# A change to a kernel

A Trainium2 kernel in Tile. Each change is traced through the code before it is run; then its result is given, and at the end why.

## The inputs

From the reference program:

~~~python
D_MODEL = 1024
BATCH = 1
SEQ = 1024
DEPTH = 1
HEAD_DIM = 64
ATTN_HEADS = 8
ATTN_WIDTH = ATTN_HEADS * HEAD_DIM
ROPE_DIM = HEAD_DIM // 4
ROPE_THETA = 500000.0
DILATED_PATTERNS = ((128, 1), (512, 4), (2048, 16))
HG_HEADS = 4
HG_EXPAND = 128
HG_VDIM = 128
HG_KDIM = HG_HEADS * HG_EXPAND
HG_WIDTH = HG_HEADS * HG_VDIM
HG_CHUNK = 64
MIX_WIDTH = ATTN_WIDTH + HG_WIDTH
IN_SIZES = (ATTN_WIDTH, ATTN_WIDTH, ATTN_WIDTH, HG_KDIM, HG_KDIM, HG_WIDTH, HG_WIDTH)
IN_COLS = sum(IN_SIZES)
D_FF = 2816
EPS = 1e-6
NEG_INF = -1e30
kernel_name = 'hymba_longnet_hgrn2_macaron_block'
_drawn_inputs = setup_inputs
def setup_inputs(seed: int = 0) -> dict:
    key = jax.random.key(seed)
    ks = jax.random.split(key, 20)
    f32 = jnp.float32
    def nrm(k, shape, fan_in):
        return jax.random.normal(k, shape, f32) * (fan_in ** -0.5)
    def gain(k, shape):
        return 1.0 + 0.02 * jax.random.normal(k, shape, f32)
    return {
        'x': jax.random.normal(ks[0], (BATCH, SEQ, D_MODEL), f32),
        'ffn1_norm': gain(ks[1], (DEPTH, D_MODEL)),
        'ffn1_w1': nrm(ks[2], (DEPTH, D_MODEL, D_FF), D_MODEL),
        'ffn1_w3': nrm(ks[3], (DEPTH, D_MODEL, D_FF), D_MODEL),
        'ffn1_w2': nrm(ks[4], (DEPTH, D_FF, D_MODEL), D_FF),
        'mix_norm': gain(ks[5], (DEPTH, D_MODEL)),
        'w_in': nrm(ks[6], (DEPTH, D_MODEL, IN_COLS), D_MODEL),
        'q_norm': gain(ks[7], (DEPTH, HEAD_DIM)),
        'k_norm': gain(ks[8], (DEPTH, HEAD_DIM)),
        'hg_lb_logits': 0.1 * jax.random.normal(ks[9], (DEPTH + 1, HG_KDIM), f32),
        'hg_out_norm': gain(ks[10], (DEPTH, HG_VDIM)),
        'w_out': nrm(ks[11], (DEPTH, MIX_WIDTH, D_MODEL), MIX_WIDTH),
        'ffn2_norm': gain(ks[12], (DEPTH, D_MODEL)),
        'ffn2_w1': nrm(ks[13], (DEPTH, D_MODEL, D_FF), D_MODEL),
        'ffn2_w3': nrm(ks[14], (DEPTH, D_MODEL, D_FF), D_MODEL),
        'ffn2_w2': nrm(ks[15], (DEPTH, D_FF, D_MODEL), D_FF),
    }
def setup_inputs(seed=0):
    import zlib
    import numpy as np
    out = dict(_drawn_inputs(seed))
    spreads = {}
    factors = {'ffn1_norm': 5.018,
     'mix_norm': 3.17,
     'q_norm': 8.0,
     'k_norm': 8.0,
     'hg_out_norm': 6.46,
     'ffn2_norm': 7.812}
    for name, (base, spread) in spreads.items():
        noise = np.random.default_rng([zlib.crc32(name.encode()), seed]).standard_normal(out[name].shape)
        drawn = base * np.exp(spread * noise) if base else spread * noise
        out[name] = __import__('jax').numpy.asarray(drawn.astype(out[name].dtype))
    for name, factor in factors.items():
        out[name] = (out[name] * factor).astype(out[name].dtype)
    return out
~~~

## The kernel

This version passes the check below. Lines that stand in the diff are not repeated here, as marked.

~~~python
from contextlib import ExitStack
import numpy as np
import concourse.bass as bass
import concourse.tile as tile
from concourse import mybir
from concourse.masks import make_identity
from concourse._compat import with_exitstack
F32 = mybir.dt.float32
F32R = mybir.dt.float32r
I32 = mybir.dt.int32
BF16 = mybir.dt.bfloat16
AF = mybir.ActivationFunctionType
ALU = mybir.AluOpType
AX = mybir.AxisListType
PSUM = bass.MemoryType.PSUM
DRAM = bass.MemoryType.DRAM
P = 128
S = 1024
D = 1024
FF = 2816
NT = S // P
KT = D // P
FT = FF // P
HD = 64
# ... lines 25 to 30 stand in the diff
EPS = 1e-6
BIG = 1e30
PATTERNS = ((128, 1), (512, 4), (2048, 16))
@with_exitstack
def hymba_kernel(ctx: ExitStack, tc: tile.TileContext, a, out, stop=None):
    nc = tc.nc
    mm = nc.tensor.matmul
    cst = ctx.enter_context(tc.tile_pool(name="cst", bufs=1))
    ident = cst.tile([P, P], F32, name="ident")
    make_identity(nc, ident)
    nhalf = cst.tile([P, 8], F32, name="nhalf")
    nc.vector.memset(nhalf, -0.5)
    eps_t = cst.tile([P, 1], F32, name="eps_t")
    nc.vector.memset(eps_t, EPS)
    dram = ctx.enter_context(tc.tile_pool(name="dram", bufs=1, space=DRAM))
    xs = [[dram.tile([P, D], F32, name=f"xs{i}_{t}") for t in range(NT)] for i in range(2)]
    gd = [[[dram.tile([P, 512], F32, name=f"gd{i}_{f}_{j}") for j in range(2)] for f in range(FT)] for i in range(2)]
    def pool(name, bufs=1, st=ctx, **kw):
        return st.enter_context(tc.tile_pool(name=name, bufs=bufs, reuse_waits="tile", **kw))
    def split(rhi, rlo, src, eng=None):
        nc.scalar.copy(rhi, src)
# ... lines 52 to 58 stand in the diff
        ms = wk.tile([P, 1], F32, tag="ms", name=f"ms{t}", bufs=2)
# ... lines 60 to 67 stand in the diff
        for g in range(2):
            pt = ps.tile([P, 4, P], F32, tag=tag, name=f"pt{t}_{g}", bufs=bufs)
            for k in range(4):
                nc.tensor.transpose(pt[:, k, :], xn[:, (4 * g + k) * P:(4 * g + k + 1) * P], ident)
            res.append(pt)
        return res
    def load_gain(name, wk):
        g = wk.tile([P, D], F32, tag="gain", name=f"gain_{name}")
        nc.scalar.dma_start(g, a[name])
        return g
    def token_side(t, xn, cb, wk, ps, tag, bufs):
        s = t % 4
        def unit(c, j):
            return cb[:, s, 2 * c + j, :]
        def val(c, j):
            return unit(c, j).bitcast(F32)
        def tmp(n):
            return wk.tile([P, 512], F32, tag="tmp", name=f"{n}_{t}", bufs=4)
        p1, p2 = [flat(p) for p in transposed(t, xn, ps, tag, bufs)]
        if t < 4:
            split(unit(0, 0), unit(0, 1), p1)
            split(unit(1, 0), unit(1, 1), p2)
            return
        t1, t2, t3, t4 = (tmp(f"t{i}") for i in range(4))
        nc.vector.tensor_sub(t1, p1, val(0, 0))
        nc.gpsimd.tensor_sub(t1, t1, val(0, 1))
        x12 = t3
        nc.scalar.copy(x12, p1)
        nc.vector.tensor_sub(t3, p2, x12)
# ... lines 97 to 116 stand in the diff
            for k in range(4):
                ks = slice(k * P, k * P + P)
# ... lines 119 to 125 stand in the diff
                nc.scalar.activation(res, ap, AF.Silu)
                gates[fp, r, c] = res
# ... lines 128 to 138 stand in the diff
            first[fp, wi] = bank, c1
            return a12, bank
# ... lines 141 to 157 stand in the diff
            if a12 is not None:
                early2(fp, wi, *a12)
            product(bb, parts(s3), 5, False)
            nc.vector.tensor_add(u3, flat(bb), c1)
            product(bc, parts(s1), 3, True)
            nc.vector.tensor_add(u3, flat(bc), u3)
            out(fp, wi, 1, 1, u3, u3)
            product(bb, parts(a22), 6, False)
            nc.vector.tensor_add(c1, flat(bb), c1)
            out(fp, wi, 1, 0, c1, c1)
# ... lines 168 to 226 stand in the diff
        g2 = load_gain("mix_norm", wk)
        def done1(t, py):
            x_t = wk.tile([P, D], F32, tag="xo", name=f"xo{t}", bufs=4)
            nc.scalar.dma_start(x_t, a["x"][t])
            for hf in range(2):
# ... lines 232 to 247 stand in the diff
    nc.vector.tensor_scalar(gn[:, 0:2, :], gn[:, 0:2, :], -(HD ** -0.5), None, op0=ALU.mult)
    rope = mp.tile([P, NT, 2, 16], F32, name="rope")
    nc.scalar.dma_start(rope, a["rope"])
    maskn = mp.tile([P, S], F32, name="maskn")
    nc.scalar.dma_start(maskn, a["maskn"])
    tril = mp.tile([P, P], I32, name="tril")
    nc.scalar.dma_start(tril, a["tril"])
    ones = mp.tile([P, P], F32, name="ones")
    nc.vector.memset(ones, 1.0)
    won = mp.tile([P, 1], F32, name="won")
    nc.scalar.dma_start(won, a["hg_out_norm"])
    lg = mp.tile([P, 2, HG], F32, name="lg")
    nc.scalar.dma_start(lg, a["hg_lb"])
    lb = mp.tile([P, 2, HG], F32, name="lb")
    lm = mp.tile([P, HG], F32, name="lm")
    nc.vector.tensor_tensor(lm, lg[:, 0, :], lg[:, 1, :], op=ALU.max)
    for i in range(2):
        nc.vector.tensor_sub(lg[:, i, :], lg[:, i, :], lm)
    nc.scalar.activation(lg, lg, AF.Exp)
    nc.vector.tensor_add(lm, lg[:, 0, :], lg[:, 1, :])
# ... lines 268 to 276 stand in the diff
            nc.gpsimd.memset(b, 0.0)
        fst = hp.tile([P, S], F32, name="fst", bufs=1)
        nc.gpsimd.memset(fst, 0.0)
        zero = hp.tile([P, P], F32, name="zero", bufs=1)
        nc.gpsimd.memset(zero, 0.0)
        def project(j):
            u = [ps.tile([P, 512], F32, tag="pj", name=f"pj{j}_{h}", bufs=3) for h in range(2)]
            w = []
            for c in range(2):
                raw = ww.tile([P, 4, P], F32, tag="raw", name=f"hraw{j}_{c}", bufs=3)
                nc.sync.dma_start(raw, a["w_hg"][j, :, 4 * c:4 * c + 4, :])
                w.append(ww.tile([P, 2, 4, P], F32R, tag="w", name=f"hw{j}_{c}", bufs=4))
                split(w[c][:, 0], w[c][:, 1], raw)
            for h in range(2):
                for k in range(KT):
                    for wj, r in ((0, hH), (0, hL), (1, hH)):
# ... lines 293 to 330 stand in the diff
            kt = hp.tile([P, NT, P], F32, tag="kt", name=f"kt{h}")
            for src, dst in ((vt, v), (ke, kt)):
                for g in range(2):
                    pt = ps.tile([P, 4, P], F32, tag="m", name=f"hpt{h}_{g}", bufs=3)
                    for k in range(4):
                        c = 4 * g + k
                        nc.tensor.transpose(pt[:, k, :], src[:, c * P:(c + 1) * P], ident)
                    nc.scalar.copy(dst[:, 4 * g:4 * g + 4, :], pt)
            ug = project(4 * h + 3)
            for c in range(2):
                nc.scalar.activation(mixR[:, h, c * 512:c * 512 + 512], ug[c], AF.Silu)
            state = zero
            for half in range(2):
                R = ps.tile([P, 4, P], F32, tag="R", name=f"R{h}_{half}")
                for q in range(4):
                    t = 4 * half + q
                    tsl = slice(t * P, (t + 1) * P)
                    am = attm[nat % 3]
                    nat += 1
                    pa = ps.tile([P, P], F32, tag="m", name=f"pa{h}_{t}", bufs=3)
                    mm(pa, kd[:, tsl], qd[:, tsl], start=True, stop=True)
                    nc.vector.copy_predicated(am, tril, pa)
                    mm(R[:, q, :], v[:, t, :], am, start=True, stop=False, skip_group_check=True)
                    for c in range(2):
                        n = 2 * t + c
                        csl = slice(n * CH, n * CH + CH)
                        rows = slice(c * CH, c * CH + CH)
                        mm(R[:, q, c * CH:c * CH + CH], state, qd[:, csl], start=False, stop=(c == 1),
                           skip_group_check=True)
                        if n < NCH - 1:
                            pu = ps.tile([P, P], F32, tag="m", name=f"pu{h}_{n}", bufs=3)
                            mm(pu, kt[rows, t, :], v[rows, t, :], start=True, stop=True)
                            ns = hp.tile([P, P], F32, tag="st", name=f"st{h}_{n}", bufs=3)
                            nc.vector.scalar_tensor_tensor(ns, state, fl[:, n:n + 1], pu, op0=ALU.mult, op1=ALU.add)
                            state = ns
                sq = hp.tile([P, 512], F32, tag="sq", name=f"sq{h}_{half}", bufs=1)
                nc.scalar.activation(sq, R, AF.Square)
                pss = ps.tile([P, 512], F32, tag="m", name=f"pss{h}_{half}", bufs=3)
                mm(pss, ones, sq, start=True, stop=True)
                rs = hp.tile([P, 512], F32, tag="rs", name=f"rs{h}_{half}", bufs=1)
                nc.scalar.activation(rs, pss, AF.Sqrt, scale=1.0 / P, bias=eps_t)
                nc.vector.reciprocal(rs, rs)
                nc.vector.tensor_mul(rs, R.rearrange("p a b -> p (a b)"), rs)
# ... lines 374 to 380 stand in the diff
            for k in range(0, KT, 2):
                raw = ww.tile([P, 2, 384], F32, tag="raw", name=f"araw{pr}_{k}", bufs=3)
                nc.sync.dma_start(raw, a["w_at"][pr, :, k:k + 2, :])
                w = ww.tile([P, 2, 2, 384], F32R, tag="w", name=f"aw{pr}_{k}", bufs=4)
                split(w[:, 0], w[:, 1], raw)
                wt[pr, k], wt[pr, k + 1] = w[:, :, 0, :], w[:, :, 1, :]
        def stage_a(pr, t):
            tsl = slice(t * P, (t + 1) * P)
            pj = ps.tile([P, 384], F32, tag="pj", name=f"apj{pr}_{t}", bufs=2)
            n = 0
            for k in range(KT):
                w = wt[pr, k]
                for l, j in ((hH, 0), (hH, 1), (hL, 0)):
                    mm(pj, l[:, k, tsl], w[:, j, :], start=(n == 0), stop=(n == 3 * KT - 1))
                    n += 1
                if k < KT - 1:
                    yield
            if t % 4 == 0:
                kk = ap.tile([P, 2, 2, 512], F32R, tag="kk", name=f"kk{pr}_{t}", bufs=3)
                V = ap.tile([P, 4, 2, HD + 1], F32, tag="V", name=f"V{pr}_{t}", bufs=3)
                nc.gpsimd.memset(V[:, :, :, HD:HD + 1], 1.0)
                kv[pr, t // 4] = kk, V
            V = kv[pr, t // 4][1]
            sq = ap.tile([P, 256], F32, tag="sq", name=f"asq{pr}_{t}")
            nc.scalar.activation(sq, pj[:, 0:256], AF.Square)
            qk = ap.tile([P, 4, HD], F32, tag="qk", name=f"qk{pr}_{t}")
            nc.vector.tensor_tensor(qk, pj[:, 0:256].rearrange("p (g d) -> p g d", g=4), gn, op=ALU.mult)
            nc.scalar.copy(V[:, t % 4, :, 0:HD], pj[:, 256:384].rearrange("p (h d) -> p h d", h=2))
            ss = ap.tile([P, 4], F32, tag="ss", name=f"ass{pr}_{t}")
            nc.vector.tensor_reduce(out=ss, in_=sq.rearrange("p (g d) -> p g d", g=4), op=ALU.add, axis=AX.X)
            nc.vector.tensor_scalar(ss, ss, 1.0 / HD, EPS, op0=ALU.mult, op1=ALU.add)
            ra = ap.tile([P, 4, 16], F32, tag="ra", name=f"ra{pr}_{t}")
            rb = ap.tile([P, 4, 16], F32, tag="rb", name=f"rb{pr}_{t}")
            nc.gpsimd.tensor_mul(ra, qk[:, :, 0:16], rope[:, t, 0, :].unsqueeze(1).broadcast_to([P, 4, 16]))
            nc.gpsimd.tensor_mul(rb[:, :, 0:8], qk[:, :, 8:16],
                                 rope[:, t, 1, 0:8].unsqueeze(1).broadcast_to([P, 4, 8]))
            nc.gpsimd.tensor_mul(rb[:, :, 8:16], qk[:, :, 0:8],
                                 rope[:, t, 1, 8:16].unsqueeze(1).broadcast_to([P, 4, 8]))
            nc.gpsimd.tensor_add(qk[:, :, 0:16], ra, rb)
            rst = ap.tile([P, 4], F32, tag="rst", name=f"arst{pr}_{t}")
            nc.gpsimd.tensor_tensor(out=rst, in0=ss, in1=nhalf[:, 0:4], op=ALU.pow)
            qk2 = ap.tile([P, 4, 2, HD], F32, tag="qk2", name=f"qk2{pr}_{t}")
            nc.vector.tensor_tensor(qk2, qk.unsqueeze(2).broadcast_to([P, 4, 2, HD]),
                                    rst.unsqueeze(2).unsqueeze(3).broadcast_to([P, 4, 2, HD]), op=ALU.mult)
            qs[pr, t] = qk2
        def stage_b(pr, t):
            kk = kv[pr, t // 4][0]
            csl = slice((t % 4) * P, (t % 4 + 1) * P)
            qk2 = qs.pop((pr, t))
            pt = ps.tile([P, 4, P], F32, tag="tr", name=f"apt{pr}_{t}")
            for g in range(4):
                nc.tensor.transpose(pt[:, g, :], qk2[:, g, :, :].rearrange("p a d -> p (a d)"), ident)
            qHL = ap.tile([P, 2, P], F32R, tag="qHL", name=f"qHL{pr}_{t}", bufs=3)
            nc.scalar.copy(qHL, pt[:, 0:2, :])
            nc.vector.tensor_sub(qHL[HD:P], pt[HD:P, 0:2, :], qHL[HD:P].bitcast(F32))
            split(kk[:, 0, :, csl], kk[:, 1, :, csl], pt[:, 2:4, :])
            qs[pr, t] = qHL
            yield
        def stage_s(pr, t):
            qHL = qs.pop((pr, t))
            nk = (t + 1) * P
            for h in range(2):
                pr_ = ap.tile([P, S], F32, tag="p", name=f"p{pr}_{t}_{h}", bufs=4)
                nm = ap.tile([P, 2], F32, tag="nm", name=f"nm{pr}_{t}_{h}", bufs=3)
                for c in range(0, nk, 512):
                    w = min(nk - c, 512)
                    sp = ps.tile([P, 512], F32, tag="s", name=f"sp{pr}_{t}_{h}_{c}", bufs=3)
                    kc = kv[pr, c // 512][0]
                    for j in range(2):
                        mm(sp[:, :w], qHL[:, h, :], kc[:, j, h, :w], start=(j == 0), stop=(j == 1))
                    nc.vector.tensor_tensor_reduce(out=pr_[:, c:c + w], in0=sp[:, :w],
                                                   in1=maskn[:, S - nk + c:S - nk + c + w], scale=1.0, scalar=3e38,
                                                   op0=ALU.add, op1=ALU.min, accum_out=nm[:, c // 512:c // 512 + 1])
                if nk > 512:
                    nc.vector.tensor_tensor(nm[:, 0:1], nm[:, 0:1], nm[:, 1:2], op=ALU.min)
                nc.scalar.activation(pr_[:, :nk], pr_[:, :nk], AF.Exp, bias=nm[:, 0:1], scale=-1.0)
                prob[pr, t, h] = pr_
                yield
        def stage_c(pr, t):
            pTs = []
            for h in range(2):
                pr_ = prob.pop((pr, t, h))
                pT = ap.tile([P, NT, P], F32, tag="pT", name=f"pT{pr}_{t}_{h}")
                for j0 in range(0, t + 1, 4):
                    j1 = min(t + 1, j0 + 4)
                    pp = ps.tile([P, 4, P], F32, tag="tr", name=f"pp{pr}_{t}_{h}_{j0}")
                    for j in range(j0, j1):
                        nc.tensor.transpose(pp[:, j - j0, :], pr_[:, j * P:(j + 1) * P], ident)
                    if j0 == 0:
                        nc.vector.tensor_copy(pT[:, j0:j1, :], pp[:, :j1 - j0, :])
                    else:
                        nc.scalar.copy(pT[:, j0:j1, :], pp[:, :j1 - j0, :])
                pTs.append(pT)
                yield
            po = ps.tile([P, 2, HD + 1], F32, tag="o", name=f"po{pr}_{t}", bufs=1)
            for h in range(2):
                for j in range(t + 1):
                    mm(po[:, h, :], pTs[h][:, j, :], kv[pr, j // 4][1][:, j % 4, h, :], start=(j == 0), stop=(j == t))
                if h == 0:
                    yield
            rc = ap.tile([P, 2], F32, tag="rc", name=f"rc{pr}_{t}")
            nc.vector.reciprocal(rc, po[:, :, HD])
            ao = ap.tile([P, 2, HD], F32, tag="ao", name=f"ao{pr}_{t}")
            nc.vector.tensor_tensor(ao, po[:, :, 0:HD], rc.unsqueeze(2).broadcast_to([P, 2, HD]), op=ALU.mult)
            yield
            pt = ps.tile([P, 4, P], F32, tag="tr", name=f"aot{pr}_{t}")
            nc.tensor.transpose(pt[:, 0, :], ao.rearrange("p h d -> p (h d)"), ident)
            nc.scalar.copy(mixA[:, pr, t * P:(t + 1) * P], pt[:, 0, :])
        def go(g, n=1):
            for _ in range(n):
                if g is not None:
                    next(g, None)
        steps = [(pr, t) for pr in range(NPAIR) for t in range(NT)]
        weights(0)
        gc = None
        with tc.manual_schedule(engines=ORDERED):
            for i in range(len(steps) + 4):
                old = gc
                ga = stage_a(*steps[i]) if i < len(steps) else None
                gs = stage_s(*steps[i - 2]) if 2 <= i < len(steps) + 2 else None
                gc = stage_c(*steps[i - 3]) if 3 <= i < len(steps) + 3 else None
                gb = stage_b(*steps[i - 1]) if 1 <= i < len(steps) + 1 else None
                d = dict(a=ga, o=old, s=gs, c=gc, b=gb)
                for g in SEQ:
                    go(d[g])
# ... lines 506 to 559 stand in the diff
            for hf in range(2):
# ... lines 561 to 567 stand in the diff
        r = [w[0].reshape(KT, P, FT, P).transpose(2, 1, 0, 3) for w in (w1, w3)]
        return c(np.stack(r, axis=1))
    def row(v):
        return c(np.broadcast_to(v.reshape(1, -1), (P, v.size)))
    win = i["w_in"][0].reshape(KT, P, 7, 4, P)
    heads = np.stack([win[:, :, s] for s in (4, 3, 5, 6)], axis=3)
    pairs = np.stack([win[:, :, s] for s in (0, 1, 2)], axis=3)
    d = {
        "x": c(i["x"].reshape(NT, P, D)),
        "ffn1_w13": w13(i["ffn1_w1"], i["ffn1_w3"]),
        "ffn2_w13": w13(i["ffn2_w1"], i["ffn2_w3"]),
        "ffn1_w2": c(i["ffn1_w2"].reshape(FT, P, D)),
        "ffn2_w2": c(i["ffn2_w2"].reshape(FT, P, D)),
        "w_hg": c(heads.transpose(2, 3, 1, 0, 4).reshape(16, P, KT, P)),
        "w_at": c(pairs.transpose(2, 1, 0, 3, 4).reshape(NPAIR, P, KT, 384)),
        "w_out": c(i["w_out"].reshape(KT, P, D)),
        "ffn1_norm": row(i["ffn1_norm"]),
        "mix_norm": row(i["mix_norm"]),
        "ffn2_norm": row(i["ffn2_norm"]),
        "q_norm": c(np.broadcast_to(i["q_norm"].reshape(1, 1, HD), (P, 2, HD))),
        "k_norm": c(np.broadcast_to(i["k_norm"].reshape(1, 1, HD), (P, 2, HD))),
        "hg_lb": c(i["hg_lb_logits"].reshape(2, HG, P).transpose(2, 0, 1)),
        "hg_out_norm": c(i["hg_out_norm"].reshape(P, 1)),
    }
    inv = (500000.0 ** (-np.arange(0, 16, 2) / 16)).astype(np.float32)
    ang = (np.arange(S, dtype=np.float32)[:, None] * inv[None, :]).astype(np.float64)
    co, si = np.cos(ang), np.sin(ang)
    tab = np.stack([np.concatenate([co, co], 1), np.concatenate([-si, si], 1)], 1).astype(np.float32)
    d["rope"] = c(tab.reshape(NT, P, 2, 16).transpose(1, 0, 2, 3))
    dist = (S - P) + np.arange(P)[:, None] - np.arange(S)[None, :]
    times = sum(((dist >= 0) & (dist <= w) & (dist % dl == 0)).astype(np.int64) for w, dl in PATTERNS)
    d["maskn"] = np.where(times > 0, -np.log(np.maximum(times, 1)), BIG).astype(np.float32)
    s_, t_ = np.arange(P)[:, None], np.arange(P)[None, :]
    d["tril"] = ((s_ <= t_) & (s_ // CH == t_ // CH)).astype(np.int32)
    return d
def kernel(**inputs):
    import concourse.bacc as bacc
    from concourse.bass_utils import run_bass_kernel_spmd
    arrays = _lay_out({k: np.asarray(v) for k, v in inputs.items()})
    nc = bacc.Bacc("TRN2", target_bir_lowering=False, num_devices=1)
    aps = {
        n: nc.dram_tensor(f"in_{n}", v.shape, mybir.dt.from_np(v.dtype), kind="ExternalInput").ap()
        for n, v in arrays.items()
    }
    out = nc.dram_tensor("out_x", (NT, P, D), F32, kind="ExternalOutput").ap()
    with tile.TileContext(nc) as tc:
        hymba_kernel(tc, aps, out)
    r = run_bass_kernel_spmd(nc, [{f"in_{n}": v for n, v in arrays.items()}], core_ids=[0])
    return r.results[0]["out_x"].reshape(1, S, D)
~~~

## The check

Each version is built for the chip and then run in the instruction-level simulator with its race detector on. The run must end, and the outputs must be finite and agree with the reference within bounds. A version can fail by a data race, a semaphore race, a deadlock, NaN or inf, wrong values, a read of memory that it has not written, or a refusal by the build. The simulator fills memory that was never written with NaN and refuses most reads of bytes that still belong to an earlier tile. Tile gives a tile its slot at its first write; tiles of one tag take their slots in the order in which the code first writes them, while other ready work may be reordered; a deadlock over slots is found when the kernel is built. The race detector takes semaphore waits and drains, with what follows from them, as order. Queue order serves between TensorE's matmuls and transposes, except in the row-tile case below; on another engine it does not order a compute instruction's write after an earlier compute instruction's read, whatever the distance. It also counts as data races, when nothing orders them, two engines on one PSUM bank and 32-partition quadrant, reads included; two matmuls from different row tiles of one tiling mode into one bank and quadrant; and two Pool instructions in which different Q7 cores both read or both write the same 16 partitions, the cores being counted from each operand's start partition. A wait on an engine's compute instruction covers its earlier compute instructions. Most reads of SBUF or PSUM bytes last written under another tensor's name are refused, padding included.

## Change 1, to the kernel above

~~~diff
--- before.py
+++ after.py
@@ -25,6 +25,11 @@
 NPAIR = 4
 HG = 4
 SEQ = "aosacaasacabcaca"
+AHEAD1 = {5: [(1, 0, 0)], 6: [(1, 0, 1), (2, 0, 0)], 7: [(1, 1, 0), (2, 0, 1), (3, 0, 0), (1, 1, 1), (2, 1, 0), (2, 1, 1)]}
+AHEAD2 = {6: [(1, 0, 0)], 7: [(1, 0, 1), (2, 0, 0), (3, 0, 0), (2, 0, 1)]}
+TEng = lambda nc: nc.vector
+XNP = ()
+ORDERED1 = {mybir.EngineType.PE}
 ORDERED = {mybir.EngineType.PE}
 CH = 64
 NCH = S // CH
@@ -52,7 +57,7 @@
         (eng or nc.vector).tensor_sub(rlo, src, rhi.bitcast(F32))
     def flat(x):
         return x.rearrange("p a b -> p (a b)")
-    def normed(t, x_t, gain_bc, wk):
+    def normed(t, x_t, gain_bc, wk, bufs=2, eng=None):
         junk = wk.tile([P, D], BF16, tag="junk", name=f"junk{t}")
         ss = wk.tile([P, 1], F32, tag="ss", name=f"ss{t}", bufs=2)
         nc.scalar.activation(junk, x_t, AF.Square, accum_out=ss)
@@ -60,8 +65,8 @@
         nc.vector.tensor_scalar(ms, ss, 1.0 / D, EPS, op0=ALU.mult, op1=ALU.add)
         rstd = wk.tile([P, 1], F32, tag="rstd", name=f"rstd{t}", bufs=2)
         nc.gpsimd.tensor_tensor(out=rstd, in0=ms, in1=nhalf[:, 0:1], op=ALU.pow)
-        xn = wk.tile([P, D], F32, tag="x", name=f"xn{t}", bufs=2)
-        nc.vector.scalar_tensor_tensor(xn, x_t, rstd, gain_bc, op0=ALU.mult, op1=ALU.mult)
+        xn = wk.tile([P, D], F32, tag="x", name=f"xn{t}", bufs=bufs)
+        (eng or nc.vector).scalar_tensor_tensor(xn, x_t, rstd, gain_bc, op0=ALU.mult, op1=ALU.mult)
         return xn
     def transposed(t, xn, ps, tag, bufs):
         res = []
@@ -97,20 +102,20 @@
         split(unit(2, 0), unit(2, 1), p2)
         nc.vector.tensor_sub(t2, p2, t1)
         split(unit(5, 0), unit(5, 1), t3, nc.gpsimd)
-        split(unit(3, 0), unit(3, 1), t1, nc.gpsimd)
+        split(unit(3, 0), unit(3, 1), t1, TEng(nc))
         split(unit(4, 0), unit(4, 1), t2)
         nc.gpsimd.tensor_sub(t4, val(1, 0), t2)
         nc.gpsimd.tensor_add(t4, t4, val(1, 1))
         split(unit(6, 0), unit(6, 1), t4)
-    def hidden(i, cb, wa, wb, wc, ps, ahead):
+    def hidden(i, cb, wa, wb, wc, ps, nraw=4):
         w13 = a[f"ffn{i + 1}_w13"]
         raws, first, gates = {}, {}, {}
         def load(fp, wi, c):
-            r = wa.tile([P, KT, P], F32, tag="raw", name=f"raw{fp}_{wi}_{c}", bufs=4)
+            r = wa.tile([P, KT, P], F32, tag="raw", name=f"raw{fp}_{wi}_{c}", bufs=nraw)
             nc.sync.dma_start(r, w13[2 * fp + c, wi])
             raws[fp, wi, c] = flat(r[:, 0:4, :]), flat(r[:, 4:8, :])
         def parts(src):
-            w = wa.tile([P, 2, 512], F32R, tag="w", name="wparts", bufs=6)
+            w = wa.tile([P, 2, 512], F32R, tag="w", name="wparts", bufs=4)
             split(w[:, 0, :], w[:, 1, :], src)
             return w
         def product(bank, w, c, start):
@@ -119,7 +124,7 @@
                 for wj, bj in ((0, 0), (0, 1), (1, 0)):
                     mm(bank, w[:, wj, ks], cb[:, :, 2 * c + bj, ks], start=(start and k == 0 and (wj, bj) == (0, 0)),
                        stop=(k == 3 and wj == 1), skip_group_check=True)
-        def half(n, tag="c", bufs=10):
+        def half(n, tag="c", bufs=8):
             return wb.tile([P, 512], F32, tag=tag, name=n, bufs=bufs)
         def out(fp, wi, r, c, ap, res):
             if wi == 0:
@@ -128,11 +133,11 @@
                 return
             g = gates.pop((fp, r, c))
             (nc.vector if (r, c) in ((0, 0), (1, 1)) else nc.gpsimd).tensor_mul(g, g, ap)
-            nc.sync.dma_start(gd[i][2 * fp + r][c], g)
+            nc.scalar.dma_start(gd[i][2 * fp + r][c], g)
         def early(fp, wi):
             load(fp, wi, 0)
             a11, a12 = raws[fp, wi, 0]
-            bank = ps.tile([P, 4, P], F32, tag="b", name=f"ba{fp}_{wi}", bufs=8)
+            bank = ps.tile([P, 4, P], F32, tag="y", name=f"ba{fp}_{wi}", bufs=6)
             product(bank, parts(a11), 0, True)
             c1 = half(f"c1{fp}_{wi}")
             nc.scalar.copy(c1, flat(bank))
@@ -141,17 +146,23 @@
         def early2(fp, wi, a12, bank):
             product(bank, parts(a12), 1, False)
             out(fp, wi, 0, 0, flat(bank), half(f"u{fp}", "u", 2) if wi == 0 else None)
-        def late(fp, wi, a12=None):
+        prepared = {}
+        def prepare(fp, wi):
             load(fp, wi, 1)
-            bank, c1 = first.pop((fp, wi))
-            (a11, _12), (a21, a22) = raws.pop((fp, wi, 0)), raws.pop((fp, wi, 1))
+            (a11, a12), (a21, a22) = raws[fp, wi, 0], raws.pop((fp, wi, 1))
             s1, s2, s3, s4 = (wc.tile([P, 512], F32, tag="s", name=f"s{j}", bufs=4) for j in range(4))
             nc.gpsimd.tensor_add(s1, a21, a22)
             nc.gpsimd.tensor_sub(s2, s1, a11)
             nc.gpsimd.tensor_sub(s3, a11, a21)
-            nc.gpsimd.tensor_sub(s4, _12, s2)
-            bb = ps.tile([P, 4, P], F32, tag="b", name=f"bb{fp}_{wi}", bufs=8)
-            bc = ps.tile([P, 4, P], F32, tag="b", name=f"bc{fp}_{wi}", bufs=8)
+            nc.gpsimd.tensor_sub(s4, a12, s2)
+            prepared[fp, wi] = a22, s1, s2, s3, s4
+        def late(fp, wi, a12=None):
+            if (fp, wi) not in prepared:
+                prepare(fp, wi)
+            bank, c1 = first.pop((fp, wi))
+            a22, s1, s2, s3, s4 = prepared.pop((fp, wi))
+            bb = ps.tile([P, 4, P], F32, tag="y", name=f"bb{fp}_{wi}", bufs=6)
+            bc = ps.tile([P, 4, P], F32, tag="y", name=f"bc{fp}_{wi}", bufs=6)
             u2, u3 = half(f"u2{fp}_{wi}"), half(f"u3{fp}_{wi}")
             product(bb, parts(s2), 4, True)
             nc.vector.tensor_add(u2, flat(bb), c1)
@@ -168,59 +179,85 @@
             product(bc, parts(s4), 2, False)
             nc.vector.tensor_add(u2, flat(bc), u2)
             out(fp, wi, 0, 1, u2, u2)
-        for n, (fp, wi) in enumerate(ahead):
-            early2(fp, wi, *early(fp, wi))
-        yield
-        for fp in range(FT // 2):
-            for wi in range(2):
-                if (fp, wi) in ahead:
-                    late(fp, wi)
+        begun = {}
+        def ahead(steps):
+            for what, fp, wi in steps:
+                if what == 1:
+                    begun[fp, wi] = early(fp, wi)
+                elif what == 2:
+                    early2(fp, wi, *begun[fp, wi])
                 else:
-                    late(fp, wi, early(fp, wi))
-    def back(i, yp, ps, finish):
+                    prepare(fp, wi)
+        def rest():
+            for fp in range(FT // 2):
+                for wi in range(2):
+                    if (fp, wi) in begun:
+                        late(fp, wi)
+                    else:
+                        late(fp, wi, early(fp, wi))
+        return ahead, rest
+    def back(i, ya, yb, ps, finish):
+        later = []
         for hh in range(2):
             py = [[ps.tile([P, 512], F32, tag="y", name=f"py{hh}_{q}_{hf}", bufs=8) for hf in range(2)] for q in range(4)]
             for f in range(FT):
-                raw = yp.tile([P, 512], F32, tag="graw", name=f"graw{f}", bufs=4)
+                yp, n = (ya, 1) if (hh, f) == (0, 0) else (yb, 3)
+                raw = yp.tile([P, 512], F32, tag="graw", name=f"graw{f}", bufs=n)
                 nc.sync.dma_start(raw, gd[i][f][hh])
-                raw2 = yp.tile([P, D], F32, tag="raw", name=f"raw2{f}", bufs=3)
+                raw2 = yp.tile([P, D], F32, tag="raw", name=f"raw2{f}", bufs=n)
                 nc.sync.dma_start(raw2, a[f"ffn{i + 1}_w2"][f])
-                g = yp.tile([P, 2, 512], F32R, tag="g", name=f"g{f}", bufs=3)
+                g = yp.tile([P, 2, 512], F32R, tag="g", name=f"g{f}", bufs=n)
                 split(g[:, 0, :], g[:, 1, :], raw)
-                w = yp.tile([P, 2, D], F32R, tag="w2", name=f"w2{f}", bufs=3)
+                w = yp.tile([P, 2, D], F32R, tag="w2", name=f"w2{f}", bufs=n)
                 split(w[:, 0, :], w[:, 1, :], raw2)
                 for q in range(4):
                     for n, (gj, wj) in enumerate(((0, 0), (0, 1), (1, 0))):
                         for hf in range(2):
                             mm(py[q][hf], g[:, gj, q * P:q * P + P], w[:, wj, hf * 512:hf * 512 + 512],
                                start=(f == 0 and n == 0), stop=(f == FT - 1 and n == 2))
+            for r in later:
+                r()
             for q in range(4):
-                finish(4 * hh + q, py[q])
-    right = ctx.enter_context(ExitStack())
+                r = finish(4 * hh + q, py[q])
+                if r is not None:
+                    if hh == 0:
+                        later.append(r)
+                    else:
+                        r()
+    big = ctx.enter_context(ExitStack())
     st = ctx.enter_context(ExitStack())
-    cbp = pool("cb1", st=right, side="right")
+    cbp = pool("cb1", st=big)
     cb = cbp.tile([P, 4, 14, 512], F32R, name="cb1")
     wa = pool("f1a", st=st)
     wb = pool("f1b", st=st)
+    wc = pool("f1c", st=st)
     ps = pool("ps1", st=st, space=PSUM)
+    ahead, rest = hidden(0, cb, wa, wb, wc, ps, 5)
     with ExitStack() as s2:
-        wk = pool("n1", st=s2)
+        wk = pool("n1", st=s2, side="right")
         g1 = load_gain("ffn1_norm", wk)
-        def start(t):
-            x_t = wk.tile([P, D], F32, tag="xi", name=f"x{t}", bufs=2)
-            nc.sync.dma_start(x_t, a["x"][t])
-            token_side(t, normed(t, x_t, g1, wk), cb, wk, ps, "b", 8)
-        for t in range(NT):
-            start(t)
-    wc = pool("f1c", st=st)
-    for _ in hidden(0, cb, wa, wb, wc, ps, [(0, 0), (0, 1)]):
-        pass
+        with tc.manual_schedule(engines=ORDERED1):
+            xn = {}
+            for t in range(NT + 1):
+                if t < NT:
+                    x_t = wk.tile([P, D], F32, tag="xi", name=f"x{t}", bufs=2)
+                    nc.sync.dma_start(x_t, a["x"][t])
+                    xn[t] = normed(t, x_t, g1, wk, eng=nc.gpsimd if t in XNP else None)
+                if t == 0:
+                    continue
+                t -= 1
+                token_side(t, xn[t], cb, wk, ps, *(("tr", 2), ("y", 6))[t % 2])
+                if t in AHEAD1:
+                    ahead(AHEAD1[t])
+    s2 = ctx.enter_context(ExitStack())
+    ya = pool("y1a", st=s2, side="right")
+    rest()
     st.close()
-    right.close()
-    hp_ = pool("hplain", st=right, side="right")
+    big.close()
+    hp_ = pool("hplain", st=big)
     hH = hp_.tile([P, KT, S], F32R, name="hH")
     hL = hp_.tile([P, KT, S], F32R, name="hL")
-    with ExitStack() as s2:
+    with s2:
         yp = pool("y1", st=s2)
         wk = pool("n1b", st=s2)
         ps = pool("ps1b", st=s2, space=PSUM)
@@ -232,16 +269,19 @@
                 c = x_t[:, hf * 512:hf * 512 + 512]
                 nc.vector.scalar_tensor_tensor(c, py[hf], 0.5, c, op0=ALU.mult, op1=ALU.add)
             nc.scalar.dma_start(xs[0][t], x_t)
-            for g, pt in enumerate(transposed(t, normed(t, x_t, g2, wk), ps, "y", 8)):
-                ks, tsl = slice(4 * g, 4 * g + 4), slice(t * P, (t + 1) * P)
-                split(hH[:, ks, tsl], hL[:, ks, tsl], pt)
-        back(0, yp, ps, done1)
+            xn = normed(t, x_t, g2, wk, 5)
+            def rest():
+                for g, pt in enumerate(transposed(t, xn, ps, "y", 8)):
+                    ks, tsl = slice(4 * g, 4 * g + 4), slice(t * P, (t + 1) * P)
+                    split(hH[:, ks, tsl], hL[:, ks, tsl], pt)
+            return rest
+        back(0, ya, yp, ps, done1)
     mx = ctx.enter_context(ExitStack())
-    mp = mx.enter_context(tc.tile_pool(name="mix", bufs=1, reuse_waits="tile"))
+    mp = mx.enter_context(tc.tile_pool(name="mix", bufs=1, side="right", reuse_waits="tile"))
     mixR = mp.tile([P, HG, S], F32, name="mixR")
     mixA = mp.tile([P, NPAIR, S], F32, name="mixA")
     mc = mx.enter_context(ExitStack())
-    mp = mc.enter_context(tc.tile_pool(name="mixc", bufs=1, reuse_waits="tile"))
+    mp = mc.enter_context(tc.tile_pool(name="mixc", bufs=1, side="right", reuse_waits="tile"))
     gn = mp.tile([P, 4, HD], F32, name="gn")
     nc.scalar.dma_start(gn[:, 0:2, :], a["q_norm"])
     nc.scalar.dma_start(gn[:, 2:4, :], a["k_norm"])
@@ -268,9 +308,9 @@
     nc.vector.reciprocal(lm, lm)
     nc.vector.tensor_mul(lb[:, 0, :], lg[:, 0, :], lm)
     nc.vector.tensor_scalar(lb[:, 1, :], lb[:, 0, :], -1.0, 1.0, op0=ALU.mult, op1=ALU.add)
-    ww = mc.enter_context(tc.tile_pool(name="ww", bufs=1, reuse_waits="tile"))
+    ww = mc.enter_context(tc.tile_pool(name="ww", bufs=1, side="right", reuse_waits="tile"))
     with ExitStack() as st:
-        hp = st.enter_context(tc.tile_pool(name="hg", bufs=2, reuse_waits="tile"))
+        hp = st.enter_context(tc.tile_pool(name="hg", bufs=2, side="right", reuse_waits="tile"))
         ps = st.enter_context(tc.tile_pool(name="psh", bufs=2, space=PSUM, reuse_waits="tile"))
         attm = [hp.tile([P, P], F32, name=f"attm{i}", bufs=1) for i in range(3)]
         for b in attm:
@@ -293,38 +333,38 @@
                         mm(u[h], w[k // 4][:, wj, k % 4, :], r[:, k, h * 512:h * 512 + 512],
                            start=(k == 0 and (wj, r) == (0, hH)), stop=(k == KT - 1 and wj == 1))
             return u
-        def big(n, bufs=2):
+        def wide(n, bufs=2):
             return hp.tile([P, S], F32, tag=n, name=n, bufs=bufs)
         nat = 0
         for h in range(HG):
             uf, uq, ui, ug = (slice(0, 0),) * 4
             uf = project(4 * h)
-            f = big("f", 1)
+            f = wide("f", 1)
             for c in range(2):
                 nc.scalar.activation(f[:, c * 512:c * 512 + 512], uf[c], AF.Sigmoid)
             nc.vector.tensor_scalar(f, f, lb[:, 1, h:h + 1], lb[:, 0, h:h + 1], op0=ALU.mult, op1=ALU.add)
-            kd = big("kd")
+            kd = wide("kd")
             nc.vector.tensor_scalar(kd, f, -1.0, 1.0, op0=ALU.mult, op1=ALU.add)
             f3, s3 = f.rearrange("p (n c) -> p n c", c=CH), fst.rearrange("p (n c) -> p n c", c=CH)
             nc.vector.tensor_copy(s3[:, :, 0:1], f3[:, :, 0:1])
             nc.vector.memset(f3[:, :, 0:1], 0.0)
-            FP = big("FP", 1)
+            FP = wide("FP", 1)
             nc.vector.tensor_tensor_scan(FP, f, fst, 0.0, op0=ALU.mult, op1=ALU.add)
-            rec = big("rec", 1)
+            rec = wide("rec", 1)
             nc.vector.reciprocal(rec, FP)
             fl = hp.tile([P, NCH], F32, tag="fl", name=f"fl{h}")
             nc.vector.tensor_copy(fl, FP.rearrange("p (n c) -> p n c", c=CH)[:, :, CH - 1])
             nc.gpsimd.tensor_mul(kd, kd, rec)
-            ke = big("ke", 1)
+            ke = wide("ke", 1)
             nc.vector.tensor_tensor(ke.rearrange("p (n c) -> p n c", c=CH), kd.rearrange("p (n c) -> p n c", c=CH),
                                     fl.unsqueeze(2).broadcast_to([P, NCH, CH]), op=ALU.mult)
             uq = project(4 * h + 1)
-            qd = big("qd")
+            qd = wide("qd")
             for c in range(2):
                 cs = slice(c * 512, c * 512 + 512)
                 nc.vector.tensor_mul(qd[:, cs], uq[c], FP[:, cs])
             ui = project(4 * h + 2)
-            vt = big("vt", 1)
+            vt = wide("vt", 1)
             for c in range(2):
                 nc.scalar.copy(vt[:, c * 512:c * 512 + 512], ui[c])
             v = hp.tile([P, NT, P], F32, tag="v", name=f"v{h}")
@@ -374,7 +414,7 @@
                 m = mixR[:, h, half * 512:half * 512 + 512]
                 nc.vector.scalar_tensor_tensor(m, rs, won, m, op0=ALU.mult, op1=ALU.mult)
     with ExitStack() as st:
-        ap = st.enter_context(tc.tile_pool(name="at", bufs=2, reuse_waits="tile"))
+        ap = st.enter_context(tc.tile_pool(name="at", bufs=2, side="right", reuse_waits="tile"))
         ps = st.enter_context(tc.tile_pool(name="psa", bufs=2, space=PSUM, reuse_waits="tile"))
         wt, kv, qs, prob = {}, {}, {}, {}
         def weights(pr):
@@ -506,54 +546,65 @@
                 if i < len(steps) and steps[i][1] == NT - 1 and steps[i][0] + 1 < NPAIR:
                     weights(steps[i][0] + 1)
     mc.close()
-    right.close()
-    cbp = pool("cb2", st=right, side="right")
+    big.close()
+    cbp = pool("cb2", st=big)
     cb = cbp.tile([P, 4, 14, 512], F32R, name="cb2")
+    s4 = ctx.enter_context(ExitStack())
     with ExitStack() as st:
-        wk = pool("n2", st=st)
-        op = pool("op", st=st)
-        ps = pool("pso", st=st, space=PSUM)
+        groups = ((0, 1, 2), (3, 4, 5), (6, 7))
+        def mixed(t, m, j):
+            return cb[:, t % 4, 4 * (1 + t // 4) + 2 * (m // 4) + j, (m % 4) * P:(m % 4) * P + P]
+        now = tc.cur_priority
+        for n, g in enumerate(groups):
+            tc.cur_priority = now + 400 * n
+            for src, u in ((mixR, 2), (mixA, 0)):
+                for t in g:
+                    v = [cb[:, t % 4, 4 * (1 + t // 4) + u + j, :].rearrange("p (m c) -> p m c", m=4) for j in range(2)]
+                    split(v[0], v[1], src[:, :, t * P:(t + 1) * P])
+        tc.cur_priority = now
+        mx.close()
+        wb = pool("f2b", st=s4, side="right")
+        wc = pool("f2c", st=s4, side="right")
+        wa = pool("f2a", st=s4, side="right")
+        s5 = ctx.enter_context(ExitStack())
+        ps = pool("pso", st=s5, space=PSUM)
+        ahead, rest = hidden(1, cb, wa, wb, wc, ps)
+        wk = pool("n2", st=st, side="right")
         order = [4, 5, 6, 7, 0, 1, 2, 3]
         g3 = load_gain("ffn2_norm", wk)
-        def mixed(t, m, j):
-            return cb[:, t % 4, 4 * (1 + t // 4) + 2 * (m // 4) + j, (m % 4) * P:(m % 4) * P + P]
-        for src, u in ((mixR, 2), (mixA, 0)):
-            for t in range(NT):
-                v = [cb[:, t % 4, 4 * (1 + t // 4) + u + j, :].rearrange("p (m c) -> p m c", m=4) for j in range(2)]
-                split(v[0], v[1], src[:, :, t * P:(t + 1) * P])
-        for g in ((0, 1, 2), (3, 4, 5), (6, 7)):
+        for n, g in enumerate(groups):
             py = {(t, hf): ps.tile([P, 512], F32, tag="y", name=f"po{t}_{hf}", bufs=6) for t in g for hf in range(2)}
+            for m in order:
+                raw = wa.tile([P, D], F32, tag="raw", name=f"oraw{m}", bufs=4)
+                nc.sync.dma_start(raw, a["w_out"][m])
+                wo = []
+                for hf in range(2):
+                    wo.append(wa.tile([P, 2, 512], F32R, tag="w", name=f"wo{m}_{hf}", bufs=4))
+                    split(wo[hf][:, 0, :], wo[hf][:, 1, :], raw[:, hf * 512:hf * 512 + 512])
+                for t in g:
+                    for l, j in ((0, 0), (0, 1), (1, 0)):
+                        for hf in range(2):
+                            mm(py[t, hf], mixed(t, m, l), wo[hf][:, j, :],
+                               start=(m == order[0] and (l, j) == (0, 0)), stop=(m == order[-1] and l == 1))
             xo = {}
             for t in g:
                 xo[t] = wk.tile([P, D], F32, tag="xo", name=f"xo2{t}", bufs=3)
                 nc.sync.dma_start(xo[t], xs[0][t])
-            for m in order:
-                raw = op.tile([P, D], F32, tag="raw", name=f"oraw{m}", bufs=3)
-                nc.sync.dma_start(raw, a["w_out"][m])
-                wo = op.tile([P, 2, D], F32R, tag="wo", name=f"wo{m}", bufs=2)
-                split(wo[:, 0, :], wo[:, 1, :], raw)
-                for t in g:
-                    for l, j in ((0, 0), (0, 1), (1, 0)):
-                        for hf in range(2):
-                            mm(py[t, hf], mixed(t, m, l), wo[:, j, hf * 512:hf * 512 + 512],
-                               start=(m == order[0] and (l, j) == (0, 0)), stop=(m == order[-1] and l == 1))
             for t in g:
                 for hf in range(2):
                     c = xo[t][:, hf * 512:hf * 512 + 512]
                     nc.vector.tensor_add(c, py[t, hf], c)
                 nc.scalar.dma_start(xs[1][t], xo[t])
                 token_side(t, normed(t, xo[t], g3, wk), cb, wk, ps, "tr", 2)
-    mx.close()
-    with ExitStack() as st:
-        wa = pool("f2a", st=st)
-        wc = pool("f2c", st=st)
-        wb = pool("f2b", st=st)
-        ps = pool("ps2", st=st, space=PSUM)
-        for _ in hidden(1, cb, wa, wb, wc, ps, [(0, 0), (0, 1)]):
-            pass
-    with ExitStack() as st:
-        yp = pool("y2", st=st)
-        ps = pool("ps2b", st=st, space=PSUM)
+                if t in AHEAD2:
+                    ahead(AHEAD2[t])
+    with ExitStack() as s2:
+        ya = pool("y2a", st=s2, side="right")
+        rest()
+        s5.close()
+        big.close()
+        yp = pool("y2", st=s2)
+        ps = pool("ps2b", st=s2, space=PSUM)
         def done2(t, py):
             x_t = yp.tile([P, D], F32, tag="xo", name=f"xo{t}", bufs=4)
             nc.scalar.dma_start(x_t, xs[1][t])
@@ -561,7 +612,7 @@
                 c = x_t[:, hf * 512:hf * 512 + 512]
                 nc.vector.scalar_tensor_tensor(c, py[hf], 0.5, c, op0=ALU.mult, op1=ALU.add)
                 nc.sync.dma_start(out[t, :, hf * 512:hf * 512 + 512], c)
-        back(1, yp, ps, done2)
+        back(1, ya, yp, ps, done2)
 def _lay_out(i):
     c = np.ascontiguousarray
     def w13(w1, w3):
~~~

### Trace

1. The diff, in order.
- Constants: `AHEAD1`, `AHEAD2`, `TEng`, `XNP = ()`, `ORDERED1`.
- `normed`: takes `bufs` and `eng`. `token_side`: the unit 3 split moves from Pool to Vector.
- `hidden`: `raw` 5 or 4 slots, `w` 6 to 4, `c` 10 to 8. Banks move from tag `b` (8) to `y` (6). The gate store moves to the scalar queue. `prepare` is cut out of `late`, and `ahead, rest` replace the generator.
- `back`: pools `ya` (one slot) and `yb` (three slots); a returned closure is deferred.
- Phase 1: pool sides, a software-pipelined loop, tags `tr`/`y` by parity.
- `done1`: `xn` gets 5 slots and its transposes are deferred.
- Mixer: pools on the right side, `big` renamed `wide`.
- Output projection: splits with changed priorities, `mx.close()` earlier, half-width `wo` tiles, hidden work started early.
- Tail: `y2a`, `s5.close()`, `big.close()`, `y2`.

2. Do early products read `cb` before it is filled? `early` uses c=0 (indices 0, 1 of all four s) and `early2` uses c=1 (indices 2, 3). Both come from `if t < 4: split(unit(0, 0)...)`. In phase 1 they start at t=5, in phase 2 at t=6. `prepare` does not read `cb`. Units 2 to 6 are read only in `late`, which `rest()` issues after t=7.

3. PSUM of phase 1: `tr` 2 + `y` 6 = 8 banks. Even t uses `tr`, odd t uses `y`. At t=5, `ba0_0` is opened and kept. At t=6, `ba0_1` is opened and `early2(0,0)` finishes the first. At t=7 two `pt` tiles and then `ba1_0`, `ba1_1` take banks: six tiles even if none had gone. An open bank keeps its accumulation, since the transposes in between write other banks and `start=False` continues it. TensorE order is code order there, and for its bank each transpose waits only for earlier evictions.

4. Raw slots. With nraw=5 the loads are 0_0_0, 0_1_0, 1_0_0, 0_0_1, 1_1_0: exactly five. `prepare(0,0)` is the last reader of 0_0_0, as `early2(0,0)` came at t=6, so the sixth load (0_1_1, in `late(0,1)`) finds a slot. 0_0_1 goes after `parts(a22)` in `late(0,0)`. In phase 2 with nraw=4: 0_0_0, 0_1_0, 0_0_1, then 0_1_1, then 1_0_0 in the slot of 0_0_0. No cycle.

5. Tag `c` with 8 slots. `c1` of four steps are written first (4), then u2, u3 of (0,0) (6) and of (0,1) (8). The gates of fp=0 are finished and stored in `late(0,1)`, which releases six. u2, u3 of (1,0) bring the live set to 4, those of (1,1) to 6. c1_1_0 is an old tile that stays live as a gate. Would a strict ring stop on it at the eleventh tile? The allocator draws from a pool of free slots, and two remain free then, so no wait on it arises. Tag `u`: u0 is consumed by `early2(0,1)`, u1 by `early2(1,1)`; two slots suffice.

6. Tag `s`, 4 slots: `prepare(0,0)` fills them, and the next `prepare` is called in `late(0,1)` after all products of `late(0,0)`. `raws[fp, wi, 0]` is no longer popped, which has no machine effect. `begun` holds `(a12, bank)`, the arguments `early2` expects. `late` finds `(0, 0)` in `prepared` and otherwise prepares first.

7. `back` with `done1`: after hh=1 has all 8 `y` banks, the deferred `transposed` calls come before `finish(4..7)`. Does the first `pt` wait for ever? Its slot comes from `py1[0]`, released by the two `scalar_tensor_tensor` of t=4. Those need only `xo4`, whose slot is free once `xn0` and the store are done, and the bank itself. Nothing there depends on `pt`, and ready Vector work may go ahead of it. `normed(4)` needs an `xn` slot while xn0 to xn3 are held: the fifth exists. Two freed banks serve pt0_0 and pt0_1, then xn0 is released for xn5. The chain moves on, so this closes through `normed(t, x_t, g2, wk, 5)`.

8. Projection. Mixed values of t<4 sit at indices 4..7, of t>=4 at 8..11. `token_side(4)` overwrites s=0 indices 4..13, that is t=0 (group 0, consumed) and t=4 itself (group 1, consumed before). t=5 overwrites s=1 (t=1 and t=5, consumed). t=6 and t=7 overwrite t=2 and t=3 (consumed) and themselves after the last matmuls. t<4 writes 0..3 only. Write-after-read is tracked from code order, and the changed `cur_priority` alters only choice among ready work. The splits read `mixR`, `mixA` and write `cb`, so a low priority can delay but cannot close a cycle with the pools that replace `mix`.

9. PSUM `pso`: `y` 6 + `tr` 2 = 8. Group (6,7) takes four `y`, leaving two for `ba0_0` and `ba0_1`. Each `wo` pair uses two of four `w` slots. `s5.close()` precedes `ps2b` with 8 banks.

10. Stack order per side. Left: cb1, f1a, f1b, f1c; all closed before hplain, then y1, n1b. Right: n1 closed, y1a, closed by `with s2`, then mix, mixc, ww, hg, at, popped in reverse. Later right: f2b, f2c, f2a, n2 (closed), y2a; left: cb2, closed, y2. Nested properly.

11. Bytes, phase 1: cb 114688, f1a 20480+16384, f1b 16384+4096, f1c 8192, n1 4096+2048+8192+8192+8192 = 30720. Sum 210944. With `cst` 576 and six 32-byte columns 192: 211712, against about 208 KiB. The earlier version had f1a 40960, f1b 24576, n1 30720 and cb: also 210944. Phase 2: 114688+20480+8192+32768+34816 = 210944, again 211712 in all. `back`: 65536+18432+55296+43008 is far below. Fits, with about 1,100 bytes left.

12. Operands: Vector `tensor_sub` on `t1` in SBUF is legal. The one-slot `ya` tiles are used only for (0,0). The gate store on the scalar queue and the read on sync both touch `gd` tiles whose order Tile keeps. In `back`, the inner `n` shadows the slot count only after its use. The closure `rest` in `done1` binds its own `xn` and `t`.

13. Weighing: no early read, no cycle over slots and no space overrun was found. The riskiest access is the deferred `pt` in `back`, taking a bank of tag `y` while all eight hold hh=1. It is closed by the fifth `xn` slot and by the independence of `scalar_tensor_tensor(c, py[hf], ...)`. A remaining doubt is how the builder treats that wait and the priority writes. The forecast is a pass.

Verdict before the run: it passes the check (chance of passing: 83 in 100).

### Result

The version passed the check.

## Why change 1 passed

A near version deadlocked:

~~~text
DeadlockException: Deadlock detected!
Tile raw0_0_1_580 (needed by I-581, InstDMACopy from kernel.py::112) is waiting for a slot of tag 'raw' of pool 'f1a' (bufs=3); all of that tag's slots are held by raw0_0_0_338, raw0_1_0_417, raw1_0_0_496.
If the tiles on a line above must be live at the same time, raise bufs= for their tag or give some of them another tag.
  line 644, in kernel: with tile.TileContext(nc) as tc:
~~~

From that version to this one (the hunks that bear on the fault; 5 others are left out):

~~~diff
--- before.py
+++ after.py
@@ -26,6 +26,9 @@
 HG = 4
 SEQ = "aosacaasacabcaca"
-AHEAD1 = {4: (0, 0), 5: (0, 1), 6: (1, 0)}
-AHEAD2 = {6: (0, 0), 7: (0, 1)}
+AHEAD1 = {5: [(1, 0, 0)], 6: [(1, 0, 1), (2, 0, 0)], 7: [(1, 1, 0), (2, 0, 1), (3, 0, 0), (1, 1, 1), (2, 1, 0), (2, 1, 1)]}
+AHEAD2 = {6: [(1, 0, 0)], 7: [(1, 0, 1), (2, 0, 0), (3, 0, 0), (2, 0, 1)]}
+TEng = lambda nc: nc.vector
+XNP = ()
+ORDERED1 = {mybir.EngineType.PE}
 ORDERED = {mybir.EngineType.PE}
 CH = 64
@@ -100,14 +103,14 @@
         nc.vector.tensor_sub(t2, p2, t1)
         split(unit(5, 0), unit(5, 1), t3, nc.gpsimd)
-        split(unit(3, 0), unit(3, 1), t1, nc.gpsimd)
+        split(unit(3, 0), unit(3, 1), t1, TEng(nc))
         split(unit(4, 0), unit(4, 1), t2)
         nc.gpsimd.tensor_sub(t4, val(1, 0), t2)
         nc.gpsimd.tensor_add(t4, t4, val(1, 1))
         split(unit(6, 0), unit(6, 1), t4)
-    def hidden(i, cb, wa, wb, wc, ps):
+    def hidden(i, cb, wa, wb, wc, ps, nraw=4):
         w13 = a[f"ffn{i + 1}_w13"]
         raws, first, gates = {}, {}, {}
         def load(fp, wi, c):
-            r = wa.tile([P, KT, P], F32, tag="raw", name=f"raw{fp}_{wi}_{c}", bufs=3)
+            r = wa.tile([P, KT, P], F32, tag="raw", name=f"raw{fp}_{wi}_{c}", bufs=nraw)
             nc.sync.dma_start(r, w13[2 * fp + c, wi])
             raws[fp, wi, c] = flat(r[:, 0:4, :]), flat(r[:, 4:8, :])
@@ -144,13 +147,19 @@
             product(bank, parts(a12), 1, False)
             out(fp, wi, 0, 0, flat(bank), half(f"u{fp}", "u", 2) if wi == 0 else None)
-        def late(fp, wi, a12=None):
+        prepared = {}
+        def prepare(fp, wi):
             load(fp, wi, 1)
-            bank, c1 = first.pop((fp, wi))
-            (a11, _12), (a21, a22) = raws.pop((fp, wi, 0)), raws.pop((fp, wi, 1))
+            (a11, a12), (a21, a22) = raws[fp, wi, 0], raws.pop((fp, wi, 1))
             s1, s2, s3, s4 = (wc.tile([P, 512], F32, tag="s", name=f"s{j}", bufs=4) for j in range(4))
             nc.gpsimd.tensor_add(s1, a21, a22)
             nc.gpsimd.tensor_sub(s2, s1, a11)
             nc.gpsimd.tensor_sub(s3, a11, a21)
-            nc.gpsimd.tensor_sub(s4, _12, s2)
+            nc.gpsimd.tensor_sub(s4, a12, s2)
+            prepared[fp, wi] = a22, s1, s2, s3, s4
+        def late(fp, wi, a12=None):
+            if (fp, wi) not in prepared:
+                prepare(fp, wi)
+            bank, c1 = first.pop((fp, wi))
+            a22, s1, s2, s3, s4 = prepared.pop((fp, wi))
             bb = ps.tile([P, 4, P], F32, tag="y", name=f"bb{fp}_{wi}", bufs=6)
             bc = ps.tile([P, 4, P], F32, tag="y", name=f"bc{fp}_{wi}", bufs=6)
@@ -171,12 +180,17 @@
             nc.vector.tensor_add(u2, flat(bc), u2)
             out(fp, wi, 0, 1, u2, u2)
-        done = []
-        def ahead(fp, wi):
-            early2(fp, wi, *early(fp, wi))
-            done.append((fp, wi))
+        begun = {}
+        def ahead(steps):
+            for what, fp, wi in steps:
+                if what == 1:
+                    begun[fp, wi] = early(fp, wi)
+                elif what == 2:
+                    early2(fp, wi, *begun[fp, wi])
+                else:
+                    prepare(fp, wi)
         def rest():
             for fp in range(FT // 2):
                 for wi in range(2):
-                    if (fp, wi) in done:
+                    if (fp, wi) in begun:
                         late(fp, wi)
                     else:
@@ -219,15 +233,21 @@
     wc = pool("f1c", st=st)
     ps = pool("ps1", st=st, space=PSUM)
-    ahead, rest = hidden(0, cb, wa, wb, wc, ps)
+    ahead, rest = hidden(0, cb, wa, wb, wc, ps, 5)
     with ExitStack() as s2:
         wk = pool("n1", st=s2, side="right")
         g1 = load_gain("ffn1_norm", wk)
-        with tc.manual_schedule(engines=ORDERED):
-            for t in range(NT):
-                x_t = wk.tile([P, D], F32, tag="xi", name=f"x{t}", bufs=2)
-                nc.sync.dma_start(x_t, a["x"][t])
-                token_side(t, normed(t, x_t, g1, wk), cb, wk, ps, "tr", 2)
+        with tc.manual_schedule(engines=ORDERED1):
+            xn = {}
+            for t in range(NT + 1):
+                if t < NT:
+                    x_t = wk.tile([P, D], F32, tag="xi", name=f"x{t}", bufs=2)
+                    nc.sync.dma_start(x_t, a["x"][t])
+                    xn[t] = normed(t, x_t, g1, wk, eng=nc.gpsimd if t in XNP else None)
+                if t == 0:
+                    continue
+                t -= 1
+                token_side(t, xn[t], cb, wk, ps, *(("tr", 2), ("y", 6))[t % 2])
                 if t in AHEAD1:
-                    ahead(*AHEAD1[t])
+                    ahead(AHEAD1[t])
     s2 = ctx.enter_context(ExitStack())
     ya = pool("y1a", st=s2, side="right")
~~~

The place most likely to break is tag `raw` of pool `f1a`. Each early step loads a tile that stays held until the Pool subtractions of the same step have read it. Those subtractions also need the step's second tile: `tensor_sub(s2, s1, a11)` follows `tensor_add(s1, a21, a22)`.

In the near version, `AHEAD1` started (0,0), (0,1) and (1,0) with `bufs=3`. Then `late(0,0)` called `load(fp, wi, 1)`. The message names this: `raw0_0_1_580` waits while `raw0_0_0_338`, `raw0_1_0_417` and `raw1_0_0_496` hold all the slots. `raw0_0_0` cannot go before `s2`, `s3` and `s4` are computed, and those need `raw0_0_1`.

The passing version starts four steps ahead, but `AHEAD1[7]` puts `prepare(0,0)` before the fourth of them. So `raw0_0_1` is the fourth load and `raw1_1_0` the fifth, and `hidden(0, cb, wa, wb, wc, ps, 5)` gives five slots. `prepare(0,0)` finishes the last reads of `raw0_0_0`, so `raw0_1_1`, the sixth load, has a slot to wait for that does come free. The second FFN begins only two steps ahead: three tiles in the default `nraw=4`.

The deciding rule is that a tile keeps its slot until its last reader, and a tag needs a slot for everything live together. It comes from the code and the message. By the same count, four slots would meet the cycle only if all four first tiles were loaded before `raw0_0_1`; in the printed order `prepare(0,0)` frees `raw0_0_0` for `raw1_1_0` (not run).

On a chip. No chip run of this version is shown, and a pass in the simulator leaves that open.

The trace in hindsight. Step 4 decided it: it counted the five loads, and named `prepare(0,0)` as the last reader of 0_0_0.

Step 3's "six tiles even if none had gone" leaves out the two `pt` tiles of t=5, which also have tag `y`. From t=5 on, eight `y` tiles are opened, so the six banks suffice because evicted `pt` tiles give theirs back.

Step 5 is wrong in one count. It says of the eleventh `c` tile "two remain free then". When `u2` of (1,1) asks, four are live (two `c1`, `u2` and `u3` of (1,0)), so four of eight are free; two remain only after `u3` of (1,1).

Step 7 credits the fifth `xn` slot with the closure, and step 13 repeats it. In `done1` the `py[hf]` reads stand before `normed`, so the banks come free without it.

The byte sums recount to 210944 and 211712. The pass settles step 13's doubt about the builder's treatment of the `pt` wait and of the priority writes in this version.

To carry over. When steps of a loop are started ahead, count the tiles of each tag held by all begun steps plus the next load needed before the oldest can be released, and compare that with `bufs`.
